# Final RMSNorm tail: how the token sums of squares become scale factors and reach the output scaling

A Trainium2 kernel in Tile, reviewed for correctness before it was run.

## The reference

~~~python
import jax, jax.numpy as jnp
from jax import lax
import numpy as np
D_MODEL = 2048
BATCH = 1
SEQ = 256
DEPTH = 1
DEC_BATCH = 1
DEC_SEQ = 64
PAST_LEN = 256
CHUNK = 64
Q_BLOCK = 128
SB_HEAD_DIM = 128
SB_HEADS = D_MODEL // 256
SB_WIDTH = SB_HEADS * SB_HEAD_DIM
SGU_GROUP_DIM = 128
SGU_GROUPS = D_MODEL // 256
SGU_WIDTH = SGU_GROUPS * SGU_GROUP_DIM
SGU_LEN = 128
D_FF = -(-8 * D_MODEL // (3 * 256)) * 256
IN_COLS = 3 * SB_WIDTH + 2 * SGU_WIDTH + 2 * D_MODEL
EPS = 1e-6
kernel_name = "stickbreak_sgu_hybrid_stream_step"
def rmsnorm(x, g):
    x32 = x.astype(jnp.float32)
    y = x32 * lax.rsqrt(jnp.mean(x32 * x32, axis=-1, keepdims=True) + EPS)
    return (y * g.astype(jnp.float32)).astype(x.dtype)
def stick_breaking_block(q_blk, q_pos, k, v, k_pos):
    z = jnp.einsum('bqhd,bkhd->bhqk', q_blk.astype(jnp.float32), k.astype(jnp.float32)) * (SB_HEAD_DIM ** -0.5)
    mask = k_pos[None, :] < q_pos[:, None]
    log_beta = jax.nn.log_sigmoid(z)
    log_stay = jnp.where(mask, jax.nn.log_sigmoid(-z), 0.0)
    log_rest = lax.cumsum(log_stay, axis=3, reverse=True) - log_stay
    w = jnp.where(mask, jnp.exp(log_beta + log_rest), 0.0)
    o = jnp.einsum('bhqk,bkhd->bqhd', w, v.astype(jnp.float32))
    return o.astype(q_blk.dtype)
def stick_breaking_prompt(q, k, v):
    B, S = q.shape[0], q.shape[1]
    nb = S // Q_BLOCK
    pos = jnp.arange(S)
    qb = q.reshape(B, nb, Q_BLOCK, SB_HEADS, SB_HEAD_DIM).transpose(1, 0, 2, 3, 4)
    pb = pos.reshape(nb, Q_BLOCK)
    out = lax.map(lambda a: stick_breaking_block(a[0], a[1], k, v, pos), (qb, pb))
    return out.transpose(1, 0, 2, 3, 4).reshape(B, S, SB_HEADS, SB_HEAD_DIM)
def stick_breaking_sample(q, k_new, v_new, cache_k_l, cache_v_l):
    past = cache_k_l.shape[1]
    t = q.shape[1]
    k = jnp.concatenate([cache_k_l, k_new], axis=1)
    v = jnp.concatenate([cache_v_l, v_new], axis=1)
    return stick_breaking_block(q, past + jnp.arange(t), k, v, jnp.arange(past + t))
def spatial_gate(u, vn, w_s, b_s):
    B, T = vn.shape[0], vn.shape[1]
    L = min(T, SGU_LEN)
    nb = T // L
    c = jnp.arange(L) // CHUNK
    mask = c[None, :] <= c[:, None]
    w = jnp.where(mask, w_s[:, :L, :L], 0.0)
    vg = vn.reshape(B, nb, L, SGU_GROUPS, SGU_GROUP_DIM)
    s = jnp.einsum('gts,bnsgc->bntgc', w, vg) + b_s[:, :L].T[None, None, :, :, None]
    return u * s.reshape(B, T, SGU_WIDTH)
def layer(x, l, cache_k, cache_v, norm_mix, w_in, b_gate, sgu_norm, w_spatial, b_spatial,
          w_branch_a, w_branch_b, w_out, norm_ffn, w_gate_up, w_down):
    B, T = x.shape[0], x.shape[1]
    xn = rmsnorm(x, norm_mix[l])
    proj = xn @ w_in[l]
    q, k, v, u, vs, g = jnp.split(proj, [SB_WIDTH, 2 * SB_WIDTH, 3 * SB_WIDTH,
                                         3 * SB_WIDTH + SGU_WIDTH, 3 * SB_WIDTH + 2 * SGU_WIDTH], axis=-1)
    q = q.reshape(B, T, SB_HEADS, SB_HEAD_DIM)
    k = k.reshape(B, T, SB_HEADS, SB_HEAD_DIM)
    v = v.reshape(B, T, SB_HEADS, SB_HEAD_DIM)
    if cache_k is None:
        a = stick_breaking_prompt(q, k, v)
    else:
        a = stick_breaking_sample(q, k, v, cache_k[l], cache_v[l])
    a = a.reshape(B, T, SB_WIDTH)
    u = jax.nn.gelu(u)
    vs = rmsnorm(jax.nn.gelu(vs), sgu_norm[l])
    bb = spatial_gate(u, vs, w_spatial[l], b_spatial[l])
    gates = jax.nn.sigmoid(g + b_gate[l])
    g_a, g_b = gates[..., :D_MODEL], gates[..., D_MODEL:]
    merged = g_a * (a @ w_branch_a[l]) + g_b * (bb @ w_branch_b[l])
    h = x + merged @ w_out[l]
    hn = rmsnorm(h, norm_ffn[l])
    gu = hn @ w_gate_up[l]
    h = h + (jax.nn.silu(gu[..., :D_FF]) * gu[..., D_FF:]) @ w_down[l]
    return h, k, v, vs
def trunk(x, cache_k, cache_v, norm_mix, w_in, b_gate, sgu_norm, w_spatial, b_spatial,
          w_branch_a, w_branch_b, w_out, norm_ffn, w_gate_up, w_down, norm_final):
    ks, vs_list, svs = [], [], []
    for l in range(DEPTH):
        x, k, v, sv = layer(x, l, cache_k, cache_v, norm_mix, w_in, b_gate, sgu_norm, w_spatial,
                            b_spatial, w_branch_a, w_branch_b, w_out, norm_ffn, w_gate_up, w_down)
        ks.append(k)
        vs_list.append(v)
        svs.append(sv)
    return rmsnorm(x, norm_final), jnp.stack(ks), jnp.stack(vs_list), jnp.stack(svs)
def setup_inputs(seed: int = 0) -> dict:
    key = jax.random.key(seed)
    ks = jax.random.split(key, 20)
    f32 = jnp.float32
    n = lambda k, shape, s: (jax.random.normal(k, shape, f32) * s)
    return {
        "x_prompt": n(ks[0], (BATCH, SEQ, D_MODEL), 1.0),
        "x_sample": n(ks[1], (DEC_BATCH, DEC_SEQ, D_MODEL), 1.0),
        "cache_k": n(ks[2], (DEPTH, DEC_BATCH, PAST_LEN, SB_HEADS, SB_HEAD_DIM), 1.0),
        "cache_v": n(ks[3], (DEPTH, DEC_BATCH, PAST_LEN, SB_HEADS, SB_HEAD_DIM), 1.0),
        "norm_mix": 1.0 + n(ks[4], (DEPTH, D_MODEL), 0.02),
        "w_in": n(ks[5], (DEPTH, D_MODEL, IN_COLS), D_MODEL ** -0.5),
        "b_gate": n(ks[6], (DEPTH, 2 * D_MODEL), 0.02),
        "sgu_norm": 1.0 + n(ks[7], (DEPTH, SGU_WIDTH), 0.02),
        "w_spatial": n(ks[8], (DEPTH, SGU_GROUPS, SGU_LEN, SGU_LEN), SGU_LEN ** -0.5),
        "b_spatial": 1.0 + n(ks[9], (DEPTH, SGU_GROUPS, SGU_LEN), 0.1),
        "w_branch_a": n(ks[10], (DEPTH, SB_WIDTH, D_MODEL), SB_WIDTH ** -0.5),
        "w_branch_b": n(ks[11], (DEPTH, SGU_WIDTH, D_MODEL), SGU_WIDTH ** -0.5),
        "w_out": n(ks[12], (DEPTH, D_MODEL, D_MODEL), D_MODEL ** -0.5),
        "norm_ffn": 1.0 + n(ks[13], (DEPTH, D_MODEL), 0.02),
        "w_gate_up": n(ks[14], (DEPTH, D_MODEL, 2 * D_FF), D_MODEL ** -0.5),
        "w_down": n(ks[15], (DEPTH, D_FF, D_MODEL), D_FF ** -0.5),
        "norm_final": 1.0 + n(ks[16], (D_MODEL,), 0.02),
    }
def reference(x_prompt, x_sample, cache_k, cache_v, norm_mix, w_in, b_gate, sgu_norm, w_spatial,
              b_spatial, w_branch_a, w_branch_b, w_out, norm_ffn, w_gate_up, w_down, norm_final):
    y_prompt, k_prompt, v_prompt, _ = trunk(
        x_prompt, None, None, norm_mix, w_in, b_gate, sgu_norm, w_spatial, b_spatial,
        w_branch_a, w_branch_b, w_out, norm_ffn, w_gate_up, w_down, norm_final)
    y_sample, k_sample, v_sample, sgu_v_sample = trunk(
        x_sample, cache_k, cache_v, norm_mix, w_in, b_gate, sgu_norm, w_spatial, b_spatial,
        w_branch_a, w_branch_b, w_out, norm_ffn, w_gate_up, w_down, norm_final)
    return (y_prompt, y_sample, k_prompt, v_prompt, k_sample, v_sample, sgu_v_sample)
_drawn_inputs = setup_inputs
def setup_inputs(seed=0):
    import zlib
    import numpy as np
    out = dict(_drawn_inputs(seed))
    spreads = {}
    factors = {'norm_mix': 2.743, 'b_gate': 8.0, 'sgu_norm': 2.84, 'norm_ffn': 4.174, 'norm_final': 2.903}
    for name, (base, spread) in spreads.items():
        noise = np.random.default_rng([zlib.crc32(name.encode()), seed]).standard_normal(out[name].shape)
        drawn = base * np.exp(spread * noise) if base else spread * noise
        out[name] = __import__('jax').numpy.asarray(drawn.astype(out[name].dtype))
    for name, factor in factors.items():
        out[name] = (out[name] * factor).astype(out[name].dtype)
    return out
~~~

## The kernel before

This version passed the check below.

~~~python
from contextlib import ExitStack
import concourse.bass as bass
import concourse.tile as tile
from concourse import mybir
from concourse._compat import with_exitstack
F32 = mybir.dt.float32
F32R = mybir.dt.float32r
AF = mybir.ActivationFunctionType
ALU = mybir.AluOpType
P = 128
TP = 256
TS = 64
T = TP + TS
D = 2048
KD = D // P
H = 8
HALF = 8
FF = 5632
KF = FF // P
SLICES = ((0, 16), (16, 16), (32, 12))
PAST = 256
EPS = 1e-6
NEG = -1.0e30
QSCALE = 128.0 ** -0.5
WARM = 10
START_BUFS = 8
@with_exitstack
def stream_step(ctx: ExitStack, tc: tile.TileContext, xT, w_in, w_a, w_b, w_out, w_gu, w_down,
                gains, ws_t, bs, ck_t, cv, y_t, k_t, v_t, sv_t):
    nc = tc.nc
    pool = lambda name, bufs=1, **kw: ctx.enter_context(tc.tile_pool(name=name, bufs=bufs, **kw))
    const = pool("const")
    wraw = pool("wraw", 3)
    wsplit = pool("wsplit", 4)
    big = pool("big")
    tmp = pool("tmp", 2)
    psum = pool("psum", space=bass.MemoryType.PSUM)
    def acc():
        return psum.tile([P, 512], F32, tag="acc", bufs=3, name="acc")
    def aux():
        return psum.tile([P, 512], F32, tag="aux", bufs=4, name="aux")
    def aux1():
        return psum.tile([P, 512], F32, tag="aux1", bufs=1, name="aux1")
    state = {"tick": 0}
    later: dict[int, list] = {}
    def at(tick, fn, *a):
        assert tick > state["tick"], (tick, state["tick"])
        later.setdefault(tick, []).append((fn, a))
    def tick():
        state["tick"] += 1
        for fn, a in later.pop(state["tick"], ()):
            fn(*a)
    def weights(src, n, view=lambda t: t):
        raw = wraw.tile([P, HALF * P], F32, tag="raw", name="raw")
        d = nc.sync.dma_start(out=view(raw[:, : n * P]), in_=src)
        if state["tick"] < 4:
            tc.keep_in_program_order(d)
        wh = wsplit.tile([P, HALF * P], F32R, tag="wh", name="wh")
        wl = wsplit.tile([P, HALF * P], F32R, tag="wl", name="wl")
        nc.scalar.copy(out=wh[:, : n * P], in_=raw[:, : n * P])
        nc.vector.tensor_tensor(out=wl[:, : n * P], in0=raw[:, : n * P],
                                in1=wh[:, : n * P].bitcast(F32), op=ALU.subtract)
        return wh, wl
    def product(ps, w, j, x, first, last):
        wh, wl = w
        a, b = wh[:, j * P : (j + 1) * P], wl[:, j * P : (j + 1) * P]
        nc.tensor.matmul(ps[:, :T], a, x[0], start=first, stop=False)
        nc.tensor.matmul(ps[:, :T], a, x[1], start=False, stop=False)
        nc.tensor.matmul(ps[:, :T], b, x[0], start=False, stop=last)
    def block(src, act):
        ps = acc()
        nk = len(act)
        for k0 in range(0, nk, HALF):
            n = min(HALF, nk - k0)
            w = weights(src[:, k0 * P : (k0 + n) * P], n)
            for j in range(n):
                product(ps, w, j, act[k0 + j], k0 + j == 0, k0 + j == nk - 1)
            tick()
        return ps[:, :T]
    def slot(tag):
        return big.tile([P, T], F32R, tag=tag, bufs=32, name=tag)
    def pair(name):
        return big.tile([P, 2 * T], F32, tag="D", bufs=8, name=name)
    def halves(n, name):
        out, both = [], []
        for i in range(n):
            if i % 2 == 0:
                t = pair(name)
                both.append(t)
            out.append(t[:, i % 2 * T : (i % 2 + 1) * T])
        return out, both
    def split(tag, src):
        hi, lo = slot(tag), slot(tag)
        nc.scalar.copy(out=hi, in_=src)
        nc.vector.tensor_tensor(out=lo, in0=src, in1=hi.bitcast(F32), op=ALU.subtract)
        return hi, lo
    def gained(tag, src, gain):
        hi, lo = slot(tag), slot(tag)
        nc.scalar.activation(out=hi, in_=src, func=AF.Copy, scale=gain)
        nc.vector.scalar_tensor_tensor(out=lo, in0=src, scalar=gain, in1=hi.bitcast(F32),
                                       op0=ALU.mult, op1=ALU.subtract)
        return hi, lo
    def t320(tag, bufs=2, dt=F32):
        return tmp.tile([P, T], dt, tag=tag, bufs=bufs, name=tag)
    const.tile([P, 72], F32, name="margin")
    mones = const.tile([P, P], F32, name="mones")
    tc.keep_in_program_order(nc.gpsimd.memset(mones, -1.0))
    gain = const.tile([P, 88], F32, name="gain")
    nc.scalar.dma_start(out=gain, in_=gains)
    g_mix, g_ffn, g_fin = gain[:, 0:16], gain[:, 16:32], gain[:, 32:48]
    g_sgu, b_gate = gain[:, 48:56], gain[:, 56:88]
    eps_t = const.tile([P, 1], F32, name="eps_t")
    nc.gpsimd.memset(eps_t, EPS)
    mhalf = const.tile([P, T // 32], F32, name="mhalf")
    nc.gpsimd.memset(mhalf, -0.5)
    warm = const.tile([P, 1], F32, name="warm")
    nc.scalar.activation(out=warm, in_=eps_t, func=AF.Square)
    class Norm:
        def __init__(self, name, total, width):
            self.name, self.width = name, width
            self.total, self.part, self.turned = total, t320("ev"), t320("bb")
        def fold(self, n):
            src = self.total if n == 64 else self.part
            dst = self.part if n == 64 else self.turned
            nc.scalar.copy(out=dst[0:n], in_=src[n : 2 * n])
            return lambda: nc.vector.tensor_tensor(out=dst[0:n], in0=src[0:n], in1=dst[0:n], op=ALU.add)
        def root(self):
            c = t320("ev")
            nc.vector.transpose(out=c[0:32], in_=self.turned[0:32])
            ms, col = (const.tile([P, T // 32], F32, tag=t, name=t) for t in ("ms", "root"))
            nc.vector.tensor_reduce(out=ms[0:32], in_=c[0:32].rearrange("t (b p) -> t b p", p=32),
                                    axis=mybir.AxisListType.X, op=ALU.add)
            nc.vector.tensor_scalar(out=ms[0:32], in0=ms[0:32], scalar1=1.0 / self.width, scalar2=EPS,
                                    op0=ALU.mult, op1=ALU.add)
            nc.gpsimd.tensor_tensor(out=col[0:32], in0=ms[0:32], in1=mhalf[0:32], op=ALU.pow)
            self.col = col
        def spread(self):
            for q in range(32, P, 32):
                tc.keep_in_program_order(nc.scalar.copy(out=self.col[q : q + 32], in_=self.col[0:32]))
            r = const.tile([P, T], F32, tag="rms", bufs=2, name=self.name)
            tc.keep_in_program_order(nc.vector.transpose(
                out=r, in_=self.col.unsqueeze(2).broadcast_to([P, T // 32, 32])))
            return r
    def norm(name, total, width):
        r = Norm(name, total, width)
        r.fold(64)()
        r.fold(32)()
        r.root()
        return r
    class Squares:
        def __init__(self, name):
            self.total = const.tile([P, T], F32, tag="total", bufs=2, name=name)
            self.n = 0
        def add(self, src, engine=None):
            if self.n == 0:
                nc.scalar.activation(out=self.total, in_=src, func=AF.Square)
            else:
                sq = t320("sq", 1)
                nc.scalar.activation(out=sq, in_=src, func=AF.Square)
                (engine or nc.gpsimd).tensor_tensor(out=self.total, in0=self.total, in1=sq, op=ALU.add)
            self.n += 1
    w_qkv = w_in[0 : 3 * H].rearrange("(b h) p k -> b p h k", h=H)
    xs = []
    first = [[acc(), acc()], [aux(), aux()], [aux(), aux()]]
    totx = const.tile([P, T], F32, tag="total", bufs=2, name="totx")
    xp = [pair("x") for _ in range(KD // 2)]
    dummy = aux1()
    unit = nc.const_aps.tensor(1.0, [P, P], F32)
    for _ in range(WARM):
        nc.tensor.matmul(dummy[:, :P], unit, unit, start=True, stop=True)
    def load_x(c, n):
        nc.sync.dma_start(out=xp[c // 2].rearrange("p (c t) -> p c t", c=2)[:, c % 2 : c % 2 + n, :],
                          in_=xT[:, c : c + n, :])
    def load_w(b, c, n):
        raw = spool.tile([P, HALF * P], F32, tag="raw0", bufs=START_BUFS, name="raw0")
        nc.sync.dma_start(out=raw[:, : 2 * n * P].rearrange("p (h k) -> p h k", h=2),
                          in_=w_qkv[b, :, 0:2, c * P : (c + n) * P])
        return raw
    def split_w(raw, n, chunks=None):
        w = ws[-1] if chunks and chunks.start else tuple(
            wsplit.tile([P, HALF * P], F32R, tag=t, name=t) for t in ("wh", "wl"))
        r, h, l = (t[:, : 2 * n * P].rearrange("p (h k) -> p h k", h=2) for t in (raw, *w))
        if chunks:
            r, h, l = (t[:, :, chunks.start * P : chunks.stop * P] for t in (r, h, l))
        nc.scalar.copy(out=h, in_=r)
        nc.vector.tensor_tensor(out=l, in0=r, in1=h.bitcast(F32), op=ALU.subtract)
        return w
    def use_w(b, wh, wl, c, n):
        for w, parts, last in ((wh, (0, 1), False), (wl, (0,), True)):
            for j in range(n):
                for h in range(2):
                    for i in parts:
                        nc.tensor.matmul(first[b][h][:, :T], w[:, (h * n + j) * P : (h * n + j + 1) * P],
                                         xs[c + j][i], start=not last and c + j + i == 0,
                                         stop=last and c + j == KD - 1)
    def x_split(c, n):
        for m in range(c, c + n):
            xs.append(gained("A", xp[m // 2][:, m % 2 * T : (m % 2 + 1) * T], g_mix[:, m : m + 1]))
    def squares(c, n):
        for x in xp[c // 2 : (c + n) // 2]:
            if x is xp[0]:
                nc.scalar.activation(out=sqx, in_=x, func=AF.Square)
            else:
                s = spool.tile([P, 2 * T], F32, tag="xx", bufs=1, name="xx")
                nc.scalar.activation(out=s, in_=x, func=AF.Square)
                nc.vector.tensor_tensor(out=sqx, in0=sqx, in1=s, op=ALU.add)
    ENGINES = {mybir.EngineType.SP, mybir.EngineType.Activation, mybir.EngineType.DVE, mybir.EngineType.PE}
    got = {}
    STEPS = ((0, 2), (2, 2), (4, 4), (8, 4), (12, 4))
    with tc.tile_pool(name="start", bufs=1) as spool, tc.manual_schedule(engines=ENGINES):
        sqx = spool.tile([P, 2 * T], F32, name="sqx")
        load_x(0, 2)
        raws = {(0, 0): load_w(0, 0, 2)}
        for b, c in ((1, 0), (2, 0)):
            raws[b, c] = load_w(b, c, 2)
        for i, (c, n) in enumerate(STEPS[1:], 1):
            for m in range(c, c + n, 2):
                load_x(m, 2)
            if c == 8:
                load_x(12, 2)
                load_x(14, 2)
            for b in range(3):
                raws[b, c] = load_w(b, c, n)
            if c == 8:
                break
        for b in range(3):
            raws[b, 12] = load_w(b, 12, 4)
        for c, n in STEPS:
            ws = []
            if c == 0:
                x_split(0, 1)
                ws.append(split_w(raws[0, 0], n, slice(0, 1)))
                x_split(1, 1)
                split_w(raws[0, 0], n, slice(1, 2))
            else:
                x_split(c, n)
                ws.append(split_w(raws[0, c], n))
            if c == 12:
                squares(12, 4)
                nc.vector.tensor_tensor(out=totx, in0=sqx[:, :T], in1=sqx[:, T:], op=ALU.add)
                rx = Norm("rx", totx, D)
            for b, k in ((1, 64), (2, 32)):
                add = rx.fold(k) if c == 12 else lambda: None
                ws.append(split_w(raws[b, c], n))
                add()
            for b in range(3):
                use_w(b, *ws[b], c, n)
            if c in (2, 4, 8):
                squares(0 if c == 2 else c, 4)
            if c == 12:
                rx.root()
    attn = {}
    att_ctx = ExitStack()
    apool = att_ctx.enter_context(tc.tile_pool(name="attn", bufs=1))
    wst = apool.tile([P, H, P], F32, name="wst")
    bsb = apool.tile([P, H, P], F32, name="bsb")
    wso = apool.tile([P, H // 2, P], F32, name="wso")
    nc.gpsimd.memset(wso, 0.0)
    def gate_load():
        tc.keep_in_program_order(nc.sync.dma_start(out=wst.rearrange("p g t -> p (g t)"), in_=ws_t))
        nc.gpsimd.memset(wst[64:128, :, 0:64], 0.0)
        by_pair = ws_t.rearrange("p (g j t) -> j p g t", j=2, t=P)
        for j in range(2):
            r = slice(j * TS, (j + 1) * TS)
            nc.gpsimd.dma_start(out=wso[r, :, r], in_=by_pair[j, 0:TS, :, 0:TS])
    def bias_load():
        tc.keep_in_program_order(
            nc.sync.dma_start(out=bsb.rearrange("p g t -> p (g t)"), in_=bs.to_broadcast([P, H * P])))
    Z, KT = 384, T + PAST
    mdiag = apool.tile([P, P], F32, name="mdiag")
    nc.gpsimd.memset(mdiag, 0.0)
    nc.gpsimd.affine_select(out=mdiag, in_=mdiag, pattern=[[-1, P]], base=0, channel_multiplier=1,
                            compare_op=ALU.is_gt, fill=NEG)
    mown = apool.tile([P, TS], F32, name="mown")
    wown = apool.tile([P, P], F32, name="wown")
    nc.gpsimd.memset(wown, 0.0)
    ROWS = (slice(0, TS), slice(TS, P))
    for r in ROWS:
        nc.gpsimd.tensor_copy(mown[r, :], mdiag[r, r])
    def att_new(p):
        attn[p] = {"q": apool.tile([P, 2, T], F32, tag="q", bufs=2, name="q"),
                   "k": apool.tile([P, 2, KT], F32, tag="k", bufs=2, name="k"),
                   "v": apool.tile([P, 2, T], F32, tag="v", bufs=2, name="v")}
    U16 = mybir.dt.uint16
    def planes(name, n):
        return pair(name)[:, 0:n].bitcast(U16).rearrange("p (w n) -> p w n", w=2)
    def apart(to, src):
        nc.scalar.copy(out=to, in_=src.bitcast(U16).rearrange("p (n w) -> p w n", w=2))
    def turn(src):
        to = planes("turned", src.shape[2])
        flat = lambda t: t.rearrange("p w n -> p (w n)")
        tc.keep_in_program_order(nc.sync.dma_start(
            out=flat(to).rearrange("p (b r) -> p b r", r=P), in_=flat(src), transpose=True))
        return to
    def together(to, src):
        nc.vector.tensor_copy(to.bitcast(U16).rearrange("p (n w) -> p w n", w=2), src)
    def att_keys(p):
        tc.keep_in_program_order(nc.sync.dma_start(
            out=attn[p]["k"][:, :, T:KT],
            in_=ck_t[:, 2 * p * PAST : (2 * p + 2) * PAST].rearrange("p (h t) -> p h t", h=2)))
    def att_rows(p):
        cvt = attn[p]["cv"] = apool.tile([P, 2, 2, P], F32, tag="cv", name="cv")
        tc.keep_in_program_order(nc.sync.dma_start(out=cvt.rearrange("p i h d -> p i (h d)"),
                                                   in_=cv[:, :, 2 * p * P : (2 * p + 2) * P]))
    def parts(src, engine=None):
        n = src.free_size()
        hi, lo = (slot("B")[:, 0:n] for _ in range(2))
        view = lambda t: t.rearrange("p (j d) -> p j d", j=src.shape[1]) if len(src.shape) == 3 else t
        nc.scalar.copy(out=view(hi), in_=src)
        (engine or nc.vector).tensor_tensor(out=view(lo), in0=src, in1=view(hi.bitcast(F32)), op=ALU.subtract)
        return hi, lo
    THREE = ((0, 0), (0, 1), (1, 0))
    def att_parts(p):
        s = attn[p]
        s["qp"] = parts(s["q"][:, :, P:TP])
        s["kp"] = [parts(s["k"][:, j, 0:TP]) for j in range(2)]
        own = s["qs"] = slot("B")[:, 0 : 4 * TS].rearrange("p (j w t) -> p j w t", j=2, w=2)
        new = s["q"][:, :, TP:T]
        nc.scalar.copy(out=own[:, :, 0], in_=new)
        nc.vector.tensor_tensor(out=own[:, :, 1], in0=new, in1=own[:, :, 0].bitcast(F32), op=ALU.subtract)
    def att_past(p):
        s = attn[p]
        s["ks"] = [parts(s["k"][:, j, TP:KT], nc.gpsimd if p or j == 0 else nc.vector) for j in range(2)]
    def att_scores(p):
        s = attn[p]
        q, k, qp = s["q"], s["k"], s["qp"]
        za, zs = (aux(), aux()), (aux(), aux())
        for j in range(2):
            nc.tensor.matmul(za[j][:, 0:P], q[:, j, 0:P], k[:, j, 0:P], start=True, stop=True)
            for a, b in THREE:
                nc.tensor.matmul(za[j][:, P:Z], qp[a][:, j * P : (j + 1) * P], s["kp"][j][b], start=a + b == 0, stop=a == 1)
        for j in range(2):
            for b in range(2):
                nc.tensor.matmul(zs[j][:, 0 : KT - TP], s["qs"][:, j].rearrange("p w t -> p (w t)"), s["ks"][j][b],
                                 start=b == 0, stop=b == 1)
        z = s["z"] = pair("z0"), pair("z1")[:, 0 : Z + TS]
        for j in range(2):
            diag = [t[:, 0:Z].rearrange("p (i t) -> p i t", i=3)[:, 0:3:2, :] for t in (z[j], za[j])]
            nc.vector.tensor_tensor(out=diag[0], in0=diag[1], in1=mdiag.unsqueeze(1).broadcast_to([P, 2, P]), op=ALU.add)
            nc.vector.tensor_copy(z[j][:, P : 2 * P], za[j][:, P : 2 * P])
        low = t320("mg", 1)
        for j, r in enumerate(ROWS):
            nc.scalar.copy(out=low[r, :], in_=zs[j][ROWS[1 - j], 0:T])
        for j, r in enumerate(ROWS):
            nc.vector.tensor_tensor(out=z[0][r, Z:], in0=zs[j][r, TS : TS + PAST], in1=low[r, TS:], op=ALU.add)
            nc.vector.tensor_tensor(out=z[1][r, Z:], in0=zs[j][r, 0:TS], in1=low[r, 0:TS], op=ALU.add)
        nc.vector.tensor_tensor(out=z[1][:, Z:], in0=z[1][:, Z:], in1=mown, op=ALU.add)
        if p == 0:
            tc.keep_in_program_order(nc.scalar.preload_act_table_set("natural_log_exp_and_others"))
        es = []
        for zz in z:
            e = pair("e")[:, : zz.shape[1]]
            nc.scalar.activation(out=e, in_=zz, func=AF.Abs)
            nc.scalar.activation(out=e, in_=e, func=AF.Exp, scale=-1.0)
            nc.scalar.activation(out=e, in_=e, func=AF.Ln, bias=1.0)
            nc.vector.scalar_tensor_tensor(out=e, in0=zz, scalar=0.0, in1=e, op0=ALU.max, op1=ALU.add)
            es.append(e)
        for j, lo, hi, begin in ((0, 0, P, 0.0), (0, P, Z, 0.0), (1, 0, P, 0.0), (1, P, Z, 0.0),
                                 (1, Z, Z + TS, 0.0), (0, Z, Z + PAST, es[1][:, Z : Z + 1])):
            back = es[j][:, lo:hi][:, ::-1]
            nc.vector.tensor_tensor_scan(out=back, data0=unit[:, 0:1].broadcast_to([P, hi - lo]), data1=back,
                                         initial=begin, op0=ALU.mult, op1=ALU.add)
        for zz, e in zip(z, es):
            nc.vector.tensor_tensor(out=zz, in0=zz, in1=e, op=ALU.subtract)
        nc.scalar.activation(out=z[0], in_=z[0], func=AF.Exp)
        nc.scalar.activation(out=z[1][:, 0:Z], in_=z[1][:, 0:Z], func=AF.Exp)
        for r in ROWS:
            nc.scalar.activation(out=wown[r, r], in_=z[1][r, Z:], func=AF.Exp)
        y = s["wp"] = planes("wp0", 5 * P), planes("wp1", 4 * P)
        apart(y[0], z[0])
        apart(y[1][:, :, 0:Z], z[1][:, 0:Z])
        apart(y[1][:, :, Z:], wown)
    def att_turn(p, what):
        s = attn[p]
        s[what] = [turn(t) for t in ((s["vp"],) if what == "vt" else s["wp"])]
    def att_join(p, what):
        s = attn[p]
        t = s[what]
        if what == "vt":
            av = s["av"] = apool.tile([P, 5 * P], F32, tag="av", name="av")
            together(av, t[0])
            s["ap"] = parts(av[:, 0 : 4 * P].rearrange("p (j d) -> p j d", j=2)[:, :, 0:P])
        else:
            wt = s["wt"] = apool.tile([P, 9 * P], F32, tag="wt", name="wt")
            together(wt[:, 0 : 5 * P], t[0])
            together(wt[:, 5 * P :], t[1])
            s["tp"] = [parts(wt[:, j * 5 * P : j * 5 * P + TP]) for j in range(2)]
    def att_out(p):
        s = attn.pop(p)
        wt, av, cvt = s["wt"], s["av"], s["cv"]
        po = aux1(), aux()
        mm = lambda out, a, b, first, last: nc.tensor.matmul(out, a, b, start=first, stop=last, skip_group_check=True)
        mm(po[0][:, TP : TP + P], av[:, 4 * P :], wt[:, 8 * P :], True, False)
        for j, r in enumerate(ROWS):
            for i in range(2):
                lo = Z + i * P + j * TS
                mm(po[0][:, TP + j * TS : TP + (j + 1) * TS], cvt[:, i, j, :], wt[:, lo : lo + TS], False, i == 1)
        for j in range(2):
            w = wt[:, j * 5 * P : j * 5 * P + Z]
            for a, b in THREE:
                mm(po[j][:, 0:TP], s["ap"][a][:, j * P : (j + 1) * P], s["tp"][j][b], a + b == 0, False)
            mm(po[j][:, P:TP], av[:, (2 * j + 1) * P : (2 * j + 2) * P], w[:, TP:], False, True)
        aT[2 * p] = split("B", po[0][:, 0:T])
        hi, lo = aT[2 * p + 1] = slot("B"), slot("B")
        for r, src in ((slice(0, TP), po[1][:, 0:TP]), (slice(TP, T), po[0][:, T : T + TS])):
            nc.scalar.copy(out=hi[:, r], in_=src)
            nc.vector.tensor_tensor(out=lo[:, r], in0=src, in1=hi[:, r].bitcast(F32), op=ALU.subtract)
    aT: dict[int, tuple] = {}
    def head_out(name, ps, h):
        s = attn[h // 2]
        o = s[name][:, h % 2, 0:T]
        if name == "q":
            nc.vector.scalar_tensor_tensor(out=o, in0=ps, scalar=QSCALE, in1=got["rx"],
                                           op0=ALU.mult, op1=ALU.mult)
        else:
            nc.vector.tensor_tensor(out=o, in0=ps, in1=got["rx"], op=ALU.mult)
            nc.gpsimd.dma_start(out=(k_t if name == "k" else v_t)[h], in_=o)
        if name == "v":
            j = h % 2
            if j == 0:
                s["vp"] = planes("vp", 5 * P)
            apart(s["vp"][:, :, j * TP : (j + 1) * TP], o[:, 0:TP])
            apart(s["vp"][:, :, 4 * P + j * TS : 4 * P + (j + 1) * TS], o[:, TP:T])
    def first_out():
        got["rx"] = rx.spread()
        for name, b in (("q", 0), ("k", 1), ("v", 2)):
            for h in range(2):
                head_out(name, first[b][h][:, :T], h)
    def attend(p, now):
        at(now + 2, att_scores, p)
        at(now + 5, att_turn, p, "vt")
        at(now + 11, att_rows, p)
        at(now + 8, att_join, p, "vt")
        at(now + 12, att_turn, p, "wt")
        at(now + 14, att_join, p, "wt")
        at(now + 16, att_out, p)
    att_new(0)
    at(state["tick"] + 1, first_out)
    at(state["tick"] + 2, att_parts, 0)
    at(state["tick"] + 2, att_keys, 0)
    at(state["tick"] + 3, att_past, 0)
    attend(0, state["tick"] + 2)
    at(state["tick"] + 14, gate_load)
    at(state["tick"] + 16, bias_load)
    for h in range(2, H):
        if h % 2 == 0:
            att_new(h // 2)
            at(state["tick"] + 6, att_keys, h // 2)
            at(state["tick"] + 9, att_past, h // 2)
        for name, b in (("k", 1), ("q", 0), ("v", 2)):
            head_out(name, block(w_in[b * H + h], xs), h)
        if h % 2:
            att_parts(h // 2)
            attend(h // 2, state["tick"])
    sq = Squares("sq_v")
    vs, _ = halves(H, "vs")
    for g in range(H):
        ps = block(w_in[4 * H + g], xs)
        t = t320("ev")
        nc.vector.tensor_tensor(out=t, in0=ps, in1=got["rx"], op=ALU.mult)
        nc.scalar.activation(out=vs[g], in_=t, func=AF.Gelu_apprx_tanh)
        sq.add(vs[g])
    nv = norm("rv", sq.total, H * P)
    us, _ = halves(H, "us")
    bT: dict[int, tuple] = {}
    vplane, vturned, vnat = {}, {}, {}
    def sgu_norm():
        got["rv"] = nv.spread()
    def sgu_gain(p):
        own = apool.tile([P, 2, T], F32, tag="q", bufs=2, name="vown")[:, 0, 0:P]
        for j in range(2):
            g = 2 * p + j
            for out, r in ((vs[g][:, 0:TP], slice(0, TP)), (own[:, j * TS : (j + 1) * TS], slice(TP, T))):
                nc.vector.scalar_tensor_tensor(out=out, in0=vs[g][:, r], scalar=g_sgu[:, g : g + 1],
                                               in1=got["rv"][:, r], op0=ALU.mult, op1=ALU.mult)
            nc.gpsimd.dma_start(out=sv_t[g], in_=own[:, j * TS : (j + 1) * TS])
        y = vplane[p] = planes("vsp", 5 * P)
        for j in range(2):
            apart(y[:, :, j * TP : (j + 1) * TP], vs[2 * p + j][:, 0:TP])
        apart(y[:, :, 4 * P :], own)
    def sgu_turn(p):
        vturned[p] = turn(vplane.pop(p))
    def sgu_join(p):
        t = apool.tile([P, 5 * P], F32, tag="av", name="vsn") if p % 2 else apool.tile([P, 9 * P], F32, tag="wt", name="vsn")
        together(t[:, 0 : 5 * P], vturned.pop(p))
        vnat[p] = t[:, 0 : 5 * P].rearrange("p (i d) -> p i d", i=5)
    def sgu_mix(p):
        vn = vnat.pop(p)
        pg = [aux(), aux()]
        nc.tensor.matmul(pg[0][:, 256:384], vn[:, 4], wso[:, p], start=True, stop=True)
        for i in range(4):
            nc.tensor.matmul(pg[i // 2][:, i % 2 * P : (i % 2 + 1) * P], vn[:, i], wst[:, 2 * p + i // 2, :],
                             start=True, stop=True)
        for j in range(2):
            g = 2 * p + j
            b = t320("bb")
            nc.vector.tensor_tensor(out=b[:, 0:TP].rearrange("p (i t) -> p i t", i=2),
                                    in0=pg[j][:, 0:TP].rearrange("p (i t) -> p i t", i=2),
                                    in1=bsb[:, g : g + 1, :].broadcast_to([P, 2, P]), op=ALU.add)
            nc.vector.tensor_tensor(out=b[:, TP:T], in0=pg[0][:, TP + j * TS : TP + (j + 1) * TS],
                                    in1=bsb[:, g, 0:TS], op=ALU.add)
            nc.vector.tensor_tensor(out=b, in0=b, in1=us[g], op=ALU.mult)
            bT[g] = split("B", b)
    base = state["tick"]
    at(base + 1, sgu_norm)
    for p, mix in enumerate((9, 11, 14, 18)):
        at(base + 1 + 3 * p, sgu_gain, p)
        at(base + 6 + 3 * p, sgu_turn, p)
        at(base + (8, 10, 13, 16)[p], sgu_join, p)
        at(base + mix, sgu_mix, p)
    for g in range(H):
        ps = block(w_in[3 * H + g], xs)
        t = t320("ev")
        nc.vector.tensor_tensor(out=t, in0=ps, in1=got["rx"], op=ALU.mult)
        nc.scalar.activation(out=us[g], in_=t, func=AF.Gelu_apprx_tanh)
    mctx = ExitStack()
    merged = []
    for m in range(KD):
        gate = []
        for i in range(2):
            ps = block(w_in[5 * H + i * KD + m], xs)
            t = t320("ev")
            nc.vector.tensor_tensor(out=t, in0=ps, in1=got["rx"], op=ALU.mult)
            gt = t320(f"gate{i}", 1)
            nc.scalar.activation(out=gt, in_=t, func=AF.Sigmoid, bias=b_gate[:, i * KD + m : i * KD + m + 1])
            gate.append(gt)
        if m == 0:
            att_ctx.close()
            mpool = mctx.enter_context(tc.tile_pool(name="merged", bufs=1))
        ps = block(w_a[m], [aT[h] for h in range(H)])
        t = t320("mg", 1)
        nc.vector.tensor_tensor(out=t, in0=ps, in1=gate[0], op=ALU.mult)
        ps = block(w_b[m], [bT[g] for g in range(H)])
        nc.vector.tensor_tensor(out=gate[1], in0=ps, in1=gate[1], op=ALU.mult)
        nc.vector.tensor_tensor(out=t, in0=t, in1=gate[1], op=ALU.add)
        hi = mpool.tile([P, T], F32R, tag="C", bufs=32, name="mh")
        lo = mpool.tile([P, T], F32R, tag="C", bufs=32, name="ml")
        nc.scalar.copy(out=hi, in_=t)
        nc.vector.tensor_tensor(out=lo, in0=t, in1=hi.bitcast(F32), op=ALU.subtract)
        merged.append((hi, lo))
    (hs, ypair), hg = halves(KD, "h"), []
    sq = Squares("sq_h")
    for m in range(KD):
        x = t320("xr")
        tc.keep_in_program_order(nc.sync.dma_start(out=x, in_=xT[:, m, :]))
        ps = block(w_out[m], merged)
        nc.vector.tensor_tensor(out=hs[m], in0=ps, in1=x, op=ALU.add)
        hg.append(gained("A", hs[m], g_ffn[:, m : m + 1]))
        sq.add(hs[m], nc.vector if m == KD - 1 else None)
    mctx.close()
    nh = norm("rh", sq.total, D)
    at(state["tick"] + 2, lambda: got.update(rh=nh.spread()))
    sqf = Squares("sq_f")
    last = const.tile([P, T], F32, name="last")
    PIECES = (slice(0, P), slice(P, T))
    keep = tc.keep_in_program_order
    for s0, n in SLICES:
        act = []
        pend = []
        def finish(pg, pu):
            t = t320("ev")
            nc.vector.tensor_tensor(out=t, in0=pg, in1=got["rh"], op=ALU.mult)
            nc.scalar.activation(out=t, in_=t, func=AF.Silu)
            u = t320("bb")
            nc.vector.tensor_tensor(out=u, in0=pu, in1=got["rh"], op=ALU.mult)
            nc.vector.tensor_tensor(out=u, in0=u, in1=t, op=ALU.mult)
            act.append(split("B", u))
        for j in range(s0, s0 + n):
            pg = block(w_gu[j], hg)
            pu = block(w_gu[KF + j], hg)
            finish(pg, pu)
        if s0 + n == KF:
            keep(nc.scalar.preload_act_table_set("abs_reciprocal_sqrt_and_small"))
        for m in range(KD):
            ps = block(w_down[m][:, s0 * P : (s0 + n) * P], act)
            if s0 + n == KF and m == KD - 1:
                for i, r in enumerate(PIECES):
                    h = hs[m][:, r]
                    keep(nc.vector.tensor_tensor(out=h, in0=ps[:, r], in1=h, op=ALU.add))
                    if i == 0:
                        keep(nc.vector.tensor_tensor(out=last[:, r], in0=h, in1=h, op=ALU.mult))
                    else:
                        keep(nc.scalar.activation(out=last[:, r], in_=h, func=AF.Square))
            else:
                nc.vector.tensor_tensor(out=hs[m], in0=ps, in1=hs[m], op=ALU.add)
            if s0 + n < KF:
                continue
            if m < KD - 1:
                sqf.add(hs[m], nc.vector)
                if m == 0:
                    nc.vector.tensor_scalar(out=sqf.total, in0=sqf.total, scalar1=EPS * D / P, scalar2=None, op0=ALU.add)
                keep(nc.vector.tensor_scalar(out=hs[m], in0=hs[m], scalar1=g_fin[:, m : m + 1], scalar2=None,
                                             op0=ALU.mult))
    sums = aux1(), aux()
    for i, t in enumerate((sqf.total, last)):
        for ps, r in zip(sums, PIECES):
            keep(nc.tensor.matmul(ps[:, r], mones, t[:, r], start=i == 0, stop=i == 1))
    keep(nc.vector.tensor_scalar(out=hs[KD - 1], in0=hs[KD - 1], scalar1=g_fin[:, KD - 1 : KD], scalar2=None,
                                 op0=ALU.mult))
    rf, root, half = const.tile([P, T], F32, tag="rms", bufs=2, name="rf"), t320("ev"), t320("bb")
    inner, outer = PIECES
    for ps, r in zip(sums, PIECES):
        keep(nc.scalar.activation(out=root[:, r], in_=ps[:, r], func=AF.Abs_reciprocal_sqrt, scale=-1.0 / D))
    keep(nc.scalar.activation(out=half[:, outer], in_=root[:, outer], func=AF.Square, scale=(0.5 / D) ** 0.5))
    e, x = half[:, inner], root[:, inner]
    keep(nc.vector.scalar_tensor_tensor(out=e, in0=sums[0][:, inner], scalar=0.5 / D, in1=x, op0=ALU.mult, op1=ALU.mult))
    keep(nc.vector.tensor_tensor(out=e, in0=e, in1=x, op=ALU.mult))
    def factor(r):
        keep(nc.vector.scalar_tensor_tensor(out=rf[:, r], in0=half[:, r], scalar=1.5, in1=root[:, r],
                                            op0=ALU.add, op1=ALU.mult))
    queues = [nc.sync, nc.scalar]
    def scaled(c, n, t):
        y = ypair[c // 2].rearrange("p (c t) -> p c t", c=2)[:, c % 2 : c % 2 + n, t]
        keep(nc.vector.tensor_tensor(out=y, in0=y, in1=rf[:, t].unsqueeze(1).broadcast_to([P, n, t.stop - t.start]),
                                     op=ALU.mult))
        keep(queues[0].dma_start(out=y_t[:, c : c + n, t], in_=y))
        queues.reverse()
    EARLY = 4
    for r in PIECES:
        if r is outer:
            keep(nc.vector.tensor_tensor(out=half[:, r], in0=half[:, r], in1=sums[1][:, r], op=ALU.mult))
        factor(r)
        for c in range(0, EARLY, 2):
            scaled(c, 2, r)
    for c in range(EARLY, KD, 2):
        scaled(c, 2, slice(0, T))
def _blocks(w):
    k, c = w.shape
    return w.reshape(k // P, P, c // P, P).transpose(2, 1, 0, 3).reshape(c // P, P, k)
def _columns(v):
    return v.reshape(-1, P).T
def kernel(**inputs):
    import numpy as np
    import concourse.bacc as bacc
    from concourse.bass_utils import run_bass_kernel_spmd
    a = {k: np.asarray(v) for k, v in inputs.items()}
    x = np.concatenate([a["x_prompt"][0], a["x_sample"][0]], axis=0)
    arrays = {
        "xT": x.T.reshape(KD, P, T).transpose(1, 0, 2),
        "w_in": _blocks(a["w_in"][0]),
        "w_a": _blocks(a["w_branch_a"][0]),
        "w_b": _blocks(a["w_branch_b"][0]),
        "w_out": _blocks(a["w_out"][0]),
        "w_gu": _blocks(a["w_gate_up"][0]),
        "w_down": _blocks(a["w_down"][0]),
        "gains": np.concatenate([_columns(a[n].reshape(-1)) for n in
                                 ("norm_mix", "norm_ffn", "norm_final", "sgu_norm", "b_gate")], axis=1),
        "ws_t": a["w_spatial"][0].transpose(2, 0, 1).reshape(P, H * P),
        "bs": a["b_spatial"][0].reshape(1, H * P),
        "ck_t": a["cache_k"][0, 0].transpose(2, 1, 0).reshape(P, H * PAST),
        "cv": a["cache_v"][0, 0].reshape(2, P, H * P).transpose(1, 0, 2),
    }
    arrays = {n: np.ascontiguousarray(v) for n, v in arrays.items()}
    outs = {"y_t": (P, KD, T), "k_t": (H, P, T), "v_t": (H, P, T), "sv_t": (H, P, TS)}
    nc = bacc.Bacc("TRN2", target_bir_lowering=False, num_devices=1)
    args = [nc.dram_tensor(n, v.shape, F32, kind="ExternalInput").ap() for n, v in arrays.items()]
    args += [nc.dram_tensor(n, s, F32, kind="ExternalOutput").ap() for n, s in outs.items()]
    with tile.TileContext(nc) as tc:
        stream_step(tc, *args)
    r = run_bass_kernel_spmd(nc, [arrays], core_ids=[0]).results[0]
    def rows(t):
        return np.ascontiguousarray(t.transpose(2, 0, 1))
    y, k, v, sv = rows(r["y_t"].transpose(1, 0, 2)), rows(r["k_t"]), rows(r["v_t"]), rows(r["sv_t"])
    return (
        y[:TP].reshape(1, TP, D), y[TP:].reshape(1, TS, D),
        k[:TP].reshape(1, 1, TP, H, P), v[:TP].reshape(1, 1, TP, H, P),
        k[TP:].reshape(1, 1, TS, H, P), v[TP:].reshape(1, 1, TS, H, P),
        sv.reshape(1, 1, TS, H * P),
    )
~~~

## The change

The last norm has 320 token sums to turn into reciprocal roots. Tokens 0–127 keep the broadcast-sum matmul with one Newton step. Tokens 128–319 are summed into two PSUM columns, rooted on GpSimd as a [128, 2] block, and spread back over all partitions by a matmul against an identity. This shortens the ScalarE and VectorE chain before the first output stores, and the early outer stores read the spread factor straight from PSUM.

~~~diff
--- before.py
+++ after.py
@@ -1,8 +1,9 @@
 from contextlib import ExitStack
 import concourse.bass as bass
 import concourse.tile as tile
 from concourse import mybir
+from concourse.masks import make_identity
 from concourse._compat import with_exitstack
 F32 = mybir.dt.float32
 F32R = mybir.dt.float32r
 AF = mybir.ActivationFunctionType
@@ -114,8 +115,12 @@
     mhalf = const.tile([P, T // 32], F32, name="mhalf")
     nc.gpsimd.memset(mhalf, -0.5)
     warm = const.tile([P, 1], F32, name="warm")
     nc.scalar.activation(out=warm, in_=eps_t, func=AF.Square)
+    tiny = const.tile([P, 1], F32, name="tiny")
+    nc.gpsimd.memset(tiny, 1e-20)
+    ident = const.tile([P, P], F32, name="ident")
+    make_identity(nc, ident)
     class Norm:
         def __init__(self, name, total, width):
             self.name, self.width = name, width
             self.total, self.part, self.turned = total, t320("ev"), t320("bb")
@@ -590,41 +595,46 @@
                 if m == 0:
                     nc.vector.tensor_scalar(out=sqf.total, in0=sqf.total, scalar1=EPS * D / P, scalar2=None, op0=ALU.add)
                 keep(nc.vector.tensor_scalar(out=hs[m], in0=hs[m], scalar1=g_fin[:, m : m + 1], scalar2=None,
                                              op0=ALU.mult))
-    sums = aux1(), aux()
+    inner, outer = PIECES
+    COLS = (slice(P, TP), slice(TP, T))
+    ps, cols = aux1(), aux()
+    keep(nc.tensor.matmul(cols[:, 1:2], mones, tiny, start=True, stop=False, skip_group_check=True))
     for i, t in enumerate((sqf.total, last)):
-        for ps, r in zip(sums, PIECES):
-            keep(nc.tensor.matmul(ps[:, r], mones, t[:, r], start=i == 0, stop=i == 1))
+        keep(nc.tensor.matmul(ps[:, inner], mones, t[:, inner], start=i == 0, stop=i == 1))
+        for c, r in enumerate(COLS):
+            keep(nc.tensor.matmul(cols[0 : r.stop - r.start, c : c + 1], t[:, r], mones[:, 0:1], start=False,
+                                  stop=i == 1, skip_group_check=True))
     keep(nc.vector.tensor_scalar(out=hs[KD - 1], in0=hs[KD - 1], scalar1=g_fin[:, KD - 1 : KD], scalar2=None,
                                  op0=ALU.mult))
     rf, root, half = const.tile([P, T], F32, tag="rms", bufs=2, name="rf"), t320("ev"), t320("bb")
-    inner, outer = PIECES
-    for ps, r in zip(sums, PIECES):
-        keep(nc.scalar.activation(out=root[:, r], in_=ps[:, r], func=AF.Abs_reciprocal_sqrt, scale=-1.0 / D))
-    keep(nc.scalar.activation(out=half[:, outer], in_=root[:, outer], func=AF.Square, scale=(0.5 / D) ** 0.5))
-    e, x = half[:, inner], root[:, inner]
-    keep(nc.vector.scalar_tensor_tensor(out=e, in0=sums[0][:, inner], scalar=0.5 / D, in1=x, op0=ALU.mult, op1=ALU.mult))
-    keep(nc.vector.tensor_tensor(out=e, in0=e, in1=x, op=ALU.mult))
-    def factor(r):
-        keep(nc.vector.scalar_tensor_tensor(out=rf[:, r], in0=half[:, r], scalar=1.5, in1=root[:, r],
-                                            op0=ALU.add, op1=ALU.mult))
+    ms, col = (const.tile([P, T // 32], F32, tag=t, name=t) for t in ("ms", "root"))
+    x, e = root[:, inner], half[:, inner]
+    keep(nc.scalar.activation(out=x, in_=ps[:, inner], func=AF.Abs_reciprocal_sqrt, scale=-1.0 / D))
+    keep(nc.scalar.activation(out=e, in_=x, func=AF.Square, scale=(0.5 / D) ** 0.5))
+    keep(nc.scalar.activation(out=ms[:, 0:2], in_=cols[:, 0:2], func=AF.Copy, scale=-1.0 / D))
+    keep(nc.gpsimd.tensor_tensor(out=col[:, 0:2], in0=ms[:, 0:2], in1=mhalf[:, 0:2], op=ALU.pow))
+    far = aux()
+    for c, r in enumerate(COLS):
+        keep(nc.tensor.matmul(far[:, r], col[:, c : c + 1].to_broadcast([P, P]), ident[:, 0 : r.stop - r.start],
+                              start=c == 0, stop=c == 1, skip_group_check=True))
+    keep(nc.scalar.copy(out=rf[:, outer], in_=far[:, outer]))
+    keep(nc.vector.tensor_tensor(out=e, in0=e, in1=ps[:, inner], op=ALU.mult))
+    keep(nc.vector.scalar_tensor_tensor(out=rf[:, inner], in0=e, scalar=1.5, in1=x, op0=ALU.add, op1=ALU.mult))
     queues = [nc.sync, nc.scalar]
-    def scaled(c, n, t):
+    def scaled(c, n, t, f):
         y = ypair[c // 2].rearrange("p (c t) -> p c t", c=2)[:, c % 2 : c % 2 + n, t]
-        keep(nc.vector.tensor_tensor(out=y, in0=y, in1=rf[:, t].unsqueeze(1).broadcast_to([P, n, t.stop - t.start]),
+        keep(nc.vector.tensor_tensor(out=y, in0=y, in1=f[:, t].unsqueeze(1).broadcast_to([P, n, t.stop - t.start]),
                                      op=ALU.mult))
         keep(queues[0].dma_start(out=y_t[:, c : c + n, t], in_=y))
         queues.reverse()
     EARLY = 4
-    for r in PIECES:
-        if r is outer:
-            keep(nc.vector.tensor_tensor(out=half[:, r], in0=half[:, r], in1=sums[1][:, r], op=ALU.mult))
-        factor(r)
+    for r, f in ((inner, rf), (outer, far)):
         for c in range(0, EARLY, 2):
-            scaled(c, 2, r)
+            scaled(c, 2, r, f)
     for c in range(EARLY, KD, 2):
-        scaled(c, 2, slice(0, T))
+        scaled(c, 2, slice(0, T), rf)
 def _blocks(w):
     k, c = w.shape
     return w.reshape(k // P, P, c // P, P).transpose(2, 1, 0, 3).reshape(c // P, P, k)
 def _columns(v):
~~~

## The check

The check is the build for the chip, then a run in the instruction-level simulator with its race detector on. The run must end, and the outputs must be finite and agree with the reference within bounds. The ways it can end:

A. it passes
B. a data race: two accesses to the same memory (SBUF, PSUM or DRAM) that nothing orders, a PSUM bank conflict among them
C. a semaphore race: a wait that different increments can meet, or an increment or clear that is not ordered with a wait and can change what the wait sees
D. deadlock or hang: instructions wait on each other for ever, whether the build finds the cycle, the simulator stops, or the run times out
E. NaN or inf turns up in an output or on the way
F. wrong values: finite, but they differ from the reference by more than the check allows
G. a read of memory that was never written or still holds another tile's data, or an access out of bounds
H. the build refuses the kernel: no space, an operand or instruction that the hardware rules do not allow, or a check of the builder such as low-precision accumulation
I. the chip stops the program with an error

## The review, before the run

**PSUM written bits in `cols` (least trusted place).** The first matmul, `cols[:, 1:2], mones, tiny, start=True`, covers all 128 partitions. By the Trainium skill's PSUM page it clears the bits of the whole 2 KiB bank in all four quadrants, then sets column 1.
- Column 0 gets `start=False` on clear bits: the first product overwrites and the second adds.
- Column 1, partitions 0–63, adds onto -1.28e-18, which is negligible.
- Column 1, partitions 64–127, keeps -1.28e-18.
- So `cols[:, 0:2]` is fully written before ScalarE reads it.
- No other `start=True` touches this bank, because `ps` is `aux1` and `far` is a separate `aux` tile.

**`far`.** `start=c==0` clears the bank. The second matmul, on columns 256–319, finds clear bits and overwrites. All of `far[:, 128:320]` is written, and only that range is read.

This use of `start=False` on columns not yet written has no exact precedent in the older code. It depends on the simulator clearing the whole bank.

**Unstopped groups.** Column 1's upper partitions never see `stop=True`. In `att_out`, columns 0–127 of `po[j]` also end without a stop and are read, under the same `skip_group_check=True`. That version passed.

**Index algebra.** `t[:, r]` as stationary with `mones[:, 0:1]` gives -sum of token `r.start + n` on partition n. The spread is sum over k of col[k]·ident[k, n] = col[n], for 128 and then 64 columns. The shapes [128,128], [64,1] and [128,64] agree.

**Numerics.**
- `scale=-1.0 / D` turns -sum into a positive mean. EPS is already inside through `EPS * D / P` in `sqf.total`.
- The filler is 1.28e-18/2048 = 6.25e-22, whose power -0.5 is 4e10. It is finite and is multiplied by identity zeros, so there is no inf·0. Without `tiny` these rows would be unwritten.
- Inner Newton: `e` = x²·0.5/D, times `ps` = -sum, then (e + 1.5)·x. This is the formula the old outer half used.

**ScalarE and VectorE on one bank.**
- `ps` is read by the activation, then by VectorE through x and `e`, so data orders the two reads.
- `far` is read by `nc.scalar.copy(out=rf[:, outer], ...)` and by VectorE in `scaled(c, 2, outer, far)`. No data edge joins these two reads, and both can become ready when `far` lands. Tile orders same-bank pairs within a tensor.
- The old `att_out` has the same pattern: a ScalarE copy of `po[0][:, T : T + TS]` beside a VectorE subtract on `po[0][:, 0:T]`. It passed.

**Slots and cycles.** The PSUM tags total 3 + 4 + 1 = 8 banks. The tail uses `aux1` once and `aux` twice. `ms` and `root` reuse single slots whose last users belong to the FFN norm. `rf` takes a free `rms` slot. The order PE, ScalarE, GpSimd, PE, ScalarE/VectorE follows program order, so no cycle appears.

**SBUF space.** Bytes per partition before the change:

| Pool | Bytes |
|---|---|
| const, tiles padded to 32 B | 7808 |
| wraw | 12288 |
| wsplit | 32768 |
| big | 102400 |
| tmp | 12800 |
| merged (the largest of start, attn, merged) | 40960 |
| Total | 209024 |

The change adds 32 for `tiny` and 512 for `ident`, giving 209568. About 212992 is usable. The padding keeps later pools 32-byte aligned for the DMA transposes.

**Operand rules.**
- A zero-step stationary operand follows the use of `unit`.
- GpSimd touches only SBUF (`ms`, `mhalf`, `col`).
- `scaled` has one PSUM input, `far`.
- `Square` and `Abs_reciprocal_sqrt` were already used under the loaded table set, and `Copy` is in every set.
- `mhalf` and `ident` cover all partitions.

**Outputs.** `rf[:, outer]` (ScalarE) and `rf[:, inner]` (VectorE) fill `rf` before `scaled(..., slice(0, T), rf)`. Chunks 0–3 get each piece once and chunks 4–15 get the full width once.

Chances: A 83%, B 4%, C 1%, D 2%, E 2%, F 3%, G 2%, H 3%, I 0%.
Forecast: A

## The result

The version passed the check.

## An earlier try

An earlier version of this change produced NaN or inf:

~~~text
NonfiniteError: root_16595 has 8192 nonfinite elements, 50%
~~~

From that version to this one:

~~~diff
--- before.py
+++ after.py
@@ -116,6 +116,8 @@
     nc.gpsimd.memset(mhalf, -0.5)
     warm = const.tile([P, 1], F32, name="warm")
     nc.scalar.activation(out=warm, in_=eps_t, func=AF.Square)
+    tiny = const.tile([P, 1], F32, name="tiny")
+    nc.gpsimd.memset(tiny, 1e-20)
     ident = const.tile([P, P], F32, name="ident")
     make_identity(nc, ident)
     class Norm:
@@ -597,8 +599,7 @@
     inner, outer = PIECES
     COLS = (slice(P, TP), slice(TP, T))
     ps, cols = aux1(), aux()
-    zero = nc.const_aps.tensor(0.0, [P, 1], F32)
-    keep(nc.tensor.matmul(cols[:, 1:2], mones, zero, start=True, stop=False, skip_group_check=True))
+    keep(nc.tensor.matmul(cols[:, 1:2], mones, tiny, start=True, stop=False, skip_group_check=True))
     for i, t in enumerate((sqf.total, last)):
         keep(nc.tensor.matmul(ps[:, inner], mones, t[:, inner], start=i == 0, stop=i == 1))
         for c, r in enumerate(COLS):
~~~

## Why

The earlier try decides the riskiest place, the unused half of the second column. `COLS` is `(slice(P, TP), slice(TP, T))`, so column 0 of `cols` holds 128 tokens and column 1 holds only 64. The later steps work on all 128 partitions of both columns: `in_=cols[:, 0:2]`, then the `ALU.pow` into `col[:, 0:2]`. Partitions 64–127 of column 1 therefore hold only what the first matmul wrote there.

In the earlier try that matmul multiplied `mones` by a constant zero. Those 64 rows were zero, stayed zero under `scale=-1.0 / D`, and zero to the power -0.5 is infinite. The message was "root_16595 has 8192 nonfinite elements, 50%". The tile named `root` is `col`. The spread matmul reads it as `col[:, c : c + 1].to_broadcast([P, P])`, a view of 128 × 128 = 16384 elements. For c = 1, 64 bad partitions × 128 repeats make 8192, exactly 50%. Had the run gone on, the infinite values would have met the zeros of `ident` rows 64–127, and infinity times zero is NaN in every sum. That continuation was not run.

With `tiny` the rows hold -128 × 1e-20 = -1.28e-18. Scaled, that is 6.25e-22, and its root factor is 4e10. This is finite, and the zeros of the identity remove it. On partitions 0–63 the same filler is added to a real sum whose size is at least EPS × D = 2.0e-3, so it is lost in rounding.

The second risk is accumulation in `cols`. The only `start=True` among the matmuls into `cols` is the filler matmul, which spans 128 partitions. The Trainium skill's PSUM page says such a matmul clears the written bits of the whole bank in the quadrants it writes. Column 0 is then overwritten by the first `start=False` product and added to by the second. Column 1 adds onto the filler.

A small slip here would be `start=i == 0` on both column matmuls. The c = 1 matmul would clear the bits of quadrants 0 and 1 after column 0 had its first part. The `last` product would then overwrite that part for tokens 128–191. The values would be finite and wrong (not run). A filler on partitions 0–63 only would leave partitions 64–127 of column 1 unwritten for the ScalarE read (not run).

In `far`, the two matmuls write disjoint columns and nothing accumulates, so `start=c == 0` suffices. Only columns 128–319 are written and read. ScalarE reads them in `keep(nc.scalar.copy(out=rf[:, outer], in_=far[:, outer]))`, and VectorE reads them in the early `scaled(c, 2, r, f)`. No data joins those readers. The scheduler's ordering of same-bank accesses within one tensor keeps them apart, and the race detector raised nothing.

`rf` is complete before its full-width use: ScalarE fills `outer`, VectorE fills `inner`, and both are issued before `scaled(c, 2, slice(0, T), rf)`. The sign is right, because -sum × (-1/D) is a positive mean with EPS already in `sqf.total`.

The evidence leaves some things open. The message names no instruction, so the broadcast read is inferred from the counts. No run removes the bank-wide clear or the ordering on `far`, and no timing is shown.

## On a chip

The Trainium skill's PSUM page reports the bank-wide clearing as measured on trn2, so the accumulation in `cols` should carry over. The same page says two engines that both read one bank and quadrant at once also collide, so the chip relies on the generated waits between ScalarE and VectorE on `far`. Nothing shown compares the chip's `pow` and `Abs_reciprocal_sqrt` results with the simulator's.

## The review in hindsight

The forecast was right. The step that decided it was following the filler through every operation: "6.25e-22, whose power -0.5 is 4e10. It is finite and is multiplied by identity zeros, so there is no inf·0." This is the place where the earlier try failed, and the review closed it with numbers.

One sentence frames the danger too narrowly: "Without `tiny` these rows would be unwritten." The earlier try did write them, with zero, and still failed, so being written was not enough; the value also had to survive the negative power.

The place named least trusted, `start=False` on cleared columns, held. The review rested it on the bank-wide clearing rule, noted that it depended on the simulator following that rule, and the pass agrees with it. The pass also agrees with the review that the kernel fits and that the ScalarE and VectorE readers of `far` do not race; it does not confirm the byte totals.

## What to carry to other kernels

When a block is padded so that one instruction can cover all its rows, follow the padding value through every later operation, not only to its first read. Zero is a bad filler before a negative power: it becomes infinite, and a later multiplication by zero does not remove it. When several accumulation groups are open at once in one PSUM bank and share a quadrant, check that they use disjoint columns and that each quadrant they use has only one `start=True`, issued first there (or, on trn2, that the region was memset to 0 first and no matmul has `start=True`).
